# A change to a kernel

A Trainium2 kernel in raw Bass. Each change is traced through the code before it is run; then its result is given, and at the end why.

## The inputs

From the reference program:

~~~python
D_MODEL = 1024
BATCH = 1
SEQ = 1024
DEPTH = 1
DEC_BATCH = 8
DEC_SEQ = 1
PAST_LEN = 4096
PAGE_SIZE = 128
N_HEADS = 8
HEAD_DIM = 64
ATT_DIM = N_HEADS * HEAD_DIM
CONV_DIM = D_MODEL - ATT_DIM
CONV_GROUPS = 8
CONV_WIDTH = 3
Q_BLOCK = 128
EPS = 1e-6
SB_BIAS_INIT = -8.0
PROJ_WIDTHS = (CONV_DIM, CONV_DIM, CONV_DIM, CONV_DIM, ATT_DIM, ATT_DIM, ATT_DIM, ATT_DIM)
PROJ_DIM = 4 * CONV_DIM + 4 * ATT_DIM
kernel_name = "hymba_shortconv_stickbreaking_decode_step"
_drawn_inputs = setup_inputs
def setup_inputs(seed: int = 0) -> dict:
    key = jax.random.key(seed)
    ks = jax.random.split(key, 20)
    n_pages = PAST_LEN // PAGE_SIZE
    n_used = DEC_BATCH * n_pages
    n_pool = n_used + max(1, n_used // 4)
    f32 = jnp.float32
    D = D_MODEL
    page_table = jax.random.permutation(ks[0], n_pool)[:n_used].reshape(DEC_BATCH, n_pages).astype(jnp.int32)
    return {
        "x_prompt": jax.random.normal(ks[1], (BATCH, SEQ, D), f32),
        "x_sample": jax.random.normal(ks[2], (DEC_BATCH, DEC_SEQ, D), f32),
        "c_prompt": jax.random.normal(ks[3], (BATCH, D), f32),
        "c_sample": jax.random.normal(ks[4], (DEC_BATCH, D), f32),
        "cache_k": jax.random.normal(ks[5], (DEPTH, n_pool, PAGE_SIZE, N_HEADS, HEAD_DIM), f32),
        "cache_v": jax.random.normal(ks[6], (DEPTH, n_pool, PAGE_SIZE, N_HEADS, HEAD_DIM), f32),
        "state_conv": jax.random.normal(ks[7], (DEPTH, DEC_BATCH, CONV_WIDTH - 1, CONV_DIM), f32),
        "page_table": page_table,
        "w_ada": jax.random.normal(ks[8], (DEPTH, D, 3 * D), f32) * (0.5 * D ** -0.5),
        "b_ada": jax.random.normal(ks[9], (DEPTH, 3 * D), f32) * 0.02,
        "g_pre": 1.0 + 0.01 * jax.random.normal(ks[10], (DEPTH, D), f32),
        "w_in": jax.random.normal(ks[11], (DEPTH, D, PROJ_DIM), f32) * D ** -0.5,
        "conv_w": jax.random.normal(ks[12], (DEPTH, CONV_WIDTH, CONV_DIM), f32) * CONV_WIDTH ** -0.5,
        "g_conv": 1.0 + 0.01 * jax.random.normal(ks[13], (DEPTH, CONV_DIM), f32),
        "b_sb": SB_BIAS_INIT + 0.1 * jax.random.normal(ks[17], (DEPTH, N_HEADS), f32),
        "g_attn": 1.0 + 0.01 * jax.random.normal(ks[14], (DEPTH, ATT_DIM), f32),
        "w_out": jax.random.normal(ks[15], (DEPTH, CONV_DIM + ATT_DIM, D), f32) * (CONV_DIM + ATT_DIM) ** -0.5,
        "g_post": 1.0 + 0.01 * jax.random.normal(ks[16], (DEPTH, D), f32),
    }
def setup_inputs(seed=0):
    import zlib
    import numpy as np
    out = dict(_drawn_inputs(seed))
    spreads = {}
    factors = {'g_pre': 4.568, 'g_conv': 8.0, 'b_sb': 7.991, 'g_attn': 8.0, 'g_post': 8.0}
    for name, (base, spread) in spreads.items():
        noise = np.random.default_rng([zlib.crc32(name.encode()), seed]).standard_normal(out[name].shape)
        drawn = base * np.exp(spread * noise) if base else spread * noise
        out[name] = __import__('jax').numpy.asarray(drawn.astype(out[name].dtype))
    for name, factor in factors.items():
        out[name] = (out[name] * factor).astype(out[name].dtype)
    return out
~~~

## The kernel

This version passes the check below. Parts that the changes do not touch are left out, as marked.

~~~python
from contextlib import ExitStack
import concourse.bass as bass
from concourse import mybir
F32 = mybir.dt.float32
BF16 = mybir.dt.bfloat16
F32R = mybir.dt.float32r
I32 = mybir.dt.int32
ALU = mybir.AluOpType
ACT = mybir.ActivationFunctionType
AX_X = mybir.AxisListType.X
P = 128
D = 1024
KT = D // P
SEQ = 1024
TT = SEQ // P
NB = 8
NT = SEQ + NB
NTP = SEQ + 32
CH = NT // 3
HALF = 512
GROUPS = HALF // P
HD = 64
NH = 8
QC = 512
PAGES = 32
NPAIR = PAGES // 2
NQUAD = PAGES // 4
EPS = 1e-6
CLAMP = 40.0
HIDE = -2.0 ** 100
ADA_AT = (6, 14)
OUT_UNITS = 2 * (TT + 1)
WO_ORDER = [0, 4, 1, 5, 2, 6, 3, 7]
LAST_PV = NPAIR - 4
POOL_CONSTS = 9
SLOTS = 32
ACT_SET = "natural_log_exp_and_others"
Q_, K_, V_, GC_, GA_, HC_, CC_, BC_ = range(8)
PART = [4, 5, 6, 3, 7, 0, 2, 1]
PJ = 24
MS = 7
M_QB0, M_KN0, M_KN1, M_KNS, M_QB1, M_CUM0, M_CUM1 = range(MS)
UNITS = [(c, i, h) for c in range(2) for i in range(4 * c + 3, -1, -1) for h in range(2)]
NU = len(UNITS)
RUPD = [u for u, (c, i, h) in enumerate(UNITS) if i > 0]
R_BA, R_GP, R_CW, R_GC, R_GA, NPAR = 0, 16, 24, 36, 40, 44
LINKS = 10
def first_col(u):
    c, i, h = UNITS[u]
    return max(0, P * (i - 4 * c))
def quad_of(slot):
    for parity, slots in ((1, (1, 3, 5, 7, 8, 10, 12, 14)), (0, (20, 22, 24, 26, 27, 28, 30, 31))):
        if slot in slots:
            return parity, slots.index(slot)
    return 0, None
def stick_breaking_mixer(nc, x_prompt, x_sample, c_prompt, c_sample, cache_k, cache_v, state_conv,
# ... lines 57 to 60 left out
    with ctx:
        ctx.enter_context(nc.allow_non_contiguous_dma(reason="per-channel rows of 512 bytes"))
        def sb(name, shape, dt=F32):
            return ctx.enter_context(nc.sbuf_tensor(name, shape, dt))
        def sem(name):
            return ctx.enter_context(nc.semaphore(name))
# ... lines 67 to 85 left out
        av = sb("av", [P, 4, QC])
        later = sb("later", [P, 2, QC])
        later_hi = sb("later_hi", [P, QC], F32R)
        later_lo = sb("later_lo", [P, QC], F32R)
        qsP = sb("qsP", [P, HALF])
        qb = sb("qb", [P, 2, HALF])
# ... lines 92 to 129 left out
        ps = ctx.enter_context(nc.psum_tensor("ps", [P, 8, HALF], F32))
        Z, OB, PJB, DB, MB = 0, 3, 4, 6, 7
# ... lines 132 to 154 left out
        hi_ready = sem("hi_ready"); lo_ready = sem("lo_ready")
        later_hi_ready = sem("later_hi_ready"); later_lo_ready = sem("later_lo_ready")
        c_full = sem("c_full"); later_ready = sem("later_ready")
        a_ready = sem("a_ready"); pv_done = sem("pv_done")
        o_free = sem("o_free")
# ... lines 160 to 185 left out
        def wo(k):
            early = {WO_ORDER[0]: qT[:, :], WO_ORDER[1]: sp[:, :, :].rearrange("p h c -> p (h c)"),
                     WO_ORDER[2]: wsl[:, 0, :, :].rearrange("p k c -> p (k c)")}
            return early.get(k, hT[:, k, 0:D])
        def ma(t):
            return (gcb if t % 2 else gab)[:, 0:D]
        def mm_(t):
            return (hcb if t % 2 else bcb)[:, 0:D]
        def yo(t):
            return (ub if t % 2 else oT)[:, 0:D]
        def tmp_s(b, k):
            return tmp[:, 192 + 32 * b + 8 * k:200 + 32 * b + 8 * k]
        def ada_cols(lo, n):
            return adaA[:, lo:lo + n] if lo < 2048 else adaB[:, lo - 2048:lo - 2048 + n]
        w_v = w_in.rearrange("a (k p) (s g c) -> s g p (a k) c", p=P, s=8, g=GROUPS)
        N_SMALL = 9
        def run_groups(eng, body, last_differs=False):
            body(0, True, False)
            if last_differs:
                with eng.Fori(1, GROUPS - 1) as g:
                    body(g, False, False)
                body(GROUPS - 1, False, True)
            else:
                with eng.Fori(1, GROUPS) as g:
                    body(g, False, False)
        block = ctx.enter_context(nc.Block())
        @block.sync
        def _(sp_e):
            def bcast(ap, n):
                return ap.to_broadcast([P, n])
            ada_v = w_ada.rearrange("a (k p) (n c) -> n p (a k) c", p=P, c=HALF)
            x_v = x_prompt.rearrange("b (h t p) d -> h p (b t) d", p=P, h=2)
            ADA_FREE = {2: 1, 3: 2, 4: 3, 5: 4, 7: 5}
            def load_ada(n, src):
                if n >= 2:
                    sp_e.wait_ge(ada_ps, ADA_FREE[n])
                sp_e.dma_start(ada_slot[n % 2], src).then_inc(ada_full[n % 2], 16)
# ... lines 223 to 253 left out
            def pair_numbers(seq, r):
                _, numbers = nc.values_load_multi_w_load_instructions(
                    pages[0:1, bass.ds(seq * PAGES + (PAGES - 2 - r), 2)], engines=[mybir.EngineType.SP],
                    min_val=0, max_val=cache_k.shape[1] - 1)
                return numbers
            def load_pair(dst, cache, numbers, full):
                for j in range(2):
                    src = cache[0][bass.ds(numbers[1 - j], 1)].rearrange("a p h d -> (a p) (h d)")
                    sp_e.dma_start(dst[:, j, :], src).then_inc(full, 16)
            wo_v = w_out.rearrange("a (k p) n -> k p (a n)", p=P)
            def load_wo(k):
                sp_e.dma_start(wo(k), wo_v[k]).then_inc(wo_full[k], 16)
            def load_v(seq, rr, used):
                numbers = pair_numbers(seq, 2 * rr)
                if used is not None:
                    sp_e.wait_ge(v_used, used)
                load_pair(vring[:, rr % 4], cache_v, numbers, v_full[rr % 4])
# ... lines 271 to 294 left out
            def last_values(rrs):
                for rr in rrs:
                    load_v(NB - 1, rr, NQUAD * (NB - 1) + rr // 2 - 1)
            sp_e.wait_ge(z_full, NU * GROUPS)
            load_wo(WO_ORDER[0])
            sp_e.wait_ge(lo_ready, NU * GROUPS)
            load_wo(WO_ORDER[1])
            sp_e.wait_ge(pj_full, PJ * GROUPS - 3)
# ... lines 303 to 307 left out
            sp_e.wait_ge(prod_ready, 32 * GROUPS)
            xr_v = x_prompt.rearrange("b (t p) d -> t (b p) d", p=P)
            def load_residual(t):
                dst = kring[:, t % 4].rearrange("p j c -> p (j c)")
                if t < TT:
                    sp_e.dma_start(dst, xr_v[t]).then_inc(xr_full[t % 4], 16)
                else:
                    sp_e.dma_start(dst[0:NB, :], x_sample.rearrange("b l d -> (b l) d")).then_inc(xr_full[t % 4], 16)
            for t in range(4):
                load_residual(t)
                last_values(range(4 + 3 * t, 7 + 3 * t))
            sp_e.wait_ge(ms_free, MS * GROUPS)
            sp_e.wait_ge(pj_free, PJ * GROUPS)
            sp_e.dma_start(k_sample.rearrange("a b l h d -> (a b l) (h d)"), kS[:, :]).then_inc(out_done, 16)
            sp_e.dma_start(v_sample.rearrange("a b l h d -> (a b l) (h d)"), vS[:, :]).then_inc(out_done, 16)
            for t in range(TT + 1):
                sp_e.wait_ge(y_ready, t + 1)
                if t < TT:
                    sp_e.dma_start(y_prompt.rearrange("b (t p) d -> t (b p) d", p=P)[t], yo(t)).then_inc(y_out[t % 2], 16)
                else:
                    sp_e.dma_start(y_sample.rearrange("b l d -> (b l) d"), yo(t)[0:NB, :]).then_inc(y_out[t % 2], 16)
                if t + 4 <= TT:
                    load_residual(t + 4)
                if t == TT - 2:
                    sp_e.wait_ge(conv_sb, 1)
                    sp_e.dma_start(conv_sample[0, :, 1, :], om[0:NB, :]).then_inc(out_done, 16)
                    sp_e.dma_start(conv_prompt[0, 0], qb[0:2, 0, :]).then_inc(out_done, 16)
            sp_e.wait_ge(out_done, 16 * 5)
            sp_e.wait_ge(kout, 16 * GROUPS)
            sp_e.wait_ge(vout, 16 * GROUPS)
            sp_e.wait_ge(y_out[0], 16 * 5)
            sp_e.wait_ge(y_out[1], 16 * 4)
        @block.gpsimd
        def _(pool):
            pool.memset(ident[:, :], 0.0).then_inc(pool_const, 1)
            pool.memset(tri, -1.0).then_inc(pool_const, 1)
            pool.memset(half[:, :], -0.5).then_inc(pool_const, 1)
            pool.memset(unseen[:, :], HIDE).then_inc(pool_const, 1)
            pool.memset(ident_b[:, :], 0.0).then_inc(pool_const, 1)
            pool.wait_ge(pool_const, 5)
            pool.affine_select(out=ident[:, :], in_=ident[:, :], compare_op=ALU.not_equal, fill=1.0, base=0,
                               pattern=[[-1, P]], channel_multiplier=1).then_inc(pool_const, 1)
            pool.affine_select(out=tri, in_=tri, compare_op=ALU.is_ge, fill=0.0, base=0,
                               pattern=[[-1, P]], channel_multiplier=1).then_inc(pool_const, 1)
            pool.affine_select(out=unseen[:, :], in_=unseen[:, :], compare_op=ALU.is_ge, fill=0.0, base=0,
                               pattern=[[-1, P]], channel_multiplier=1).then_inc(pool_const, 1)
            pool.affine_select(out=ident_b[:, :], in_=ident_b[:, :], compare_op=ALU.not_equal, fill=1.0, base=0,
                               pattern=[[-1, P]], channel_multiplier=1).then_inc(pool_const, 1)
            pool.wait_ge(var_ready, 2)
            pool.tensor_tensor(rs[:, 0:TT], ss[:, 0:TT], half[:, 0:TT], ALU.pow).then_inc(rstd_ready, 1)
            pool.tensor_tensor(rs[0:NB, TT:TT + 1], ss[0:NB, TT:TT + 1], half[0:NB, 0:1], ALU.pow).then_inc(rstd_ready, 1)
            def body(g, first, last):
                for t in range(SLOTS):
                    if t % 16 == 0:
                        pool.wait_ge(ms_free, MS * g + (M_QB1 if t else M_QB0) + 1)
                    pool.wait_ge(k_full[t % 4], 32 * (8 * g + t // 4 + 1))
                    if not (first and t < 2):
                        pool.wait_ge(red_done, 32 * g + t - 1)
                    pool.tensor_tensor(
                        prod[:, t % 2].rearrange("p (j c) -> p j c", j=2), kring[:, t % 4],
                        qb[:, t // 16].unsqueeze(1).to_broadcast([P, 2, HALF]), ALU.mult).then_inc(prod_ready, 1)
                    if t - 10 in RUPD:
                        u = t - 10
                        pool.wait_ge(later_hi_ready, len(RUPD) * g + RUPD.index(u) + 1)
                        pool.tensor_tensor(later_lo[:, first_col(u):QC], later[:, UNITS[u][2], first_col(u):QC],
                                           later_hi[:, first_col(u):QC], ALU.subtract).then_inc(later_lo_ready, 1)
            run_groups(pool, body)
            pool.wait_ge(ss_var, 1)
            pool.tensor_tensor(rs[:, 0:16], ss[:, 0:16], half[:, 0:16], ALU.pow).then_inc(ss_rstd, 1)
            for t in range(TT + 1):
                n = P if t < TT else NB
                if t == TT - 1:
                    pool.wait_ge(ss_var, 2)
                    pool.tensor_tensor(rs[0:NB, 16:18], ss[0:NB, 16:18], half[0:NB, 0:2], ALU.pow).then_inc(ss_rstd, 1)
                pool.wait_ge(m_var, t + 1)
                pool.tensor_tensor(rs[0:n, 20 + t % 2:21 + t % 2], ss[0:n, 20 + t % 2:21 + t % 2],
                                   half[0:n, 0:1], ALU.pow).then_inc(m_rstd, 1)
        @block.scalar
        def _(act):
            def run(out, in_, func, done, **kw):
                nc.scalar.activation(out, in_, func, **kw).then_inc(done, 1)
            act.preload_act_table_set(ACT_SET)
            act.wait_ge(c_in, 32)
            run(cwk, cnat, ACT.Abs, c_act)
            act.wait_ge(c_act, 1)
            run(cwk, cwk, ACT.Exp, c_act, scale=-1.0)
            act.wait_ge(c_act, 2)
            run(cwk, cwk, ACT.Ln, c_act, bias=1.0)
            act.wait_ge(c_w, 1)
            run(cwk, cwk, ACT.Exp, c_act)
            for t in range(TT):
                if t % 4 == 0:
                    act.wait_ge(x_in[t // 4], 16)
                if t >= 2:
                    act.wait_ge(ssq, t - 1)
                run((tmp if t % 2 else hcb)[:, 0:D], xy[:, t, :], ACT.Square, ssq, accum_out=ss[:, t:t + 1])
            act.wait_ge(ssq, TT)
            act.wait_ge(small_in, 16 * N_SMALL)
            run(tmp[0:NB, 0:D], xs, ACT.Square, ssq, accum_out=ss[0:NB, TT:TT + 1])
            def ada_copy(n):
                act.wait_ge(ada_ps, n + 1)
                run(ada_cols(HALF * n, HALF), ps[:, PJB + n % 2, :], ACT.Copy, ada_copied)
            for n in range(2):
                ada_copy(n)
            for n in range(0, 2 * KT, 2):
                if n in ADA_AT:
                    ada_copy(2 + ADA_AT.index(n))
                act.wait_ge(xT_full, n + 1)
                run(hT[:, n // 2, 0:HALF], ps[:, n % 4, :], ACT.Copy, xT_act)
            act.wait_ge(qs_ps, 1)
            run(qsP[:, :], ps[:, DB, :], ACT.Copy, qs_copied, scale=HD ** -0.5)
            def gate_strips(n):
                act.wait_ge(ada_ps, 5 + n)
                run(ada_cols(HALF * (4 + n), HALF), ps[:, DB, :], ACT.Copy, ada_copied)
            def load_w(g, s):
                act.dma_start(wsl[:, s % 2, :, :], w_v[PART[s]][bass.ds(g, 1)].rearrange("a p k c -> (a p) k c"))\
                    .then_inc(w_full[s % 2], 16)
            def evac(g, first, last, m):
                act.wait_ge(pj_full, PJ * g + m + 1)
                if m % 3 == 2 and 2 <= m <= 17:
                    load_w(g, m // 3 + 2)
                if m in (20, 23) and not last:
                    load_w(g + 1, m // 3 - 6)
                src = ps[:, PJB + m % 2, :]
                if m < 3:
                    n = CH if m < 2 else SEQ - 2 * CH
                    cols = slice(CH * m, CH * m + n)
# ... lines 435 to 449 left out
            def silu_step(g, k, step):
                if step == 0:
                    act.wait_ge(pj_free, PJ * g + (15 if k else 12))
                    if k:
                        act.wait_ge(silu_done, 2 * g + 1)
                    run(tmp[:, :], (gab if k else gcb)[:, :], ACT.Abs, s_abs)
                elif step == 1:
                    act.wait_ge(s_abs, 2 * g + k + 1)
                    run(tmp[:, :], tmp[:, :], ACT.Exp, s_exp, scale=-1.0)
                else:
                    act.wait_ge(s_exp, 2 * g + k + 1)
                    run(tmp[:, :], tmp[:, :], ACT.Ln, s_ln, bias=1.0)
            def silu_end(g, k):
                act.wait_ge(s_min, 2 * g + k + 1)
                run(tmp[:, :], tmp[:, :], ACT.Exp, s_sig)
            def decode_ln(g, k):
                act.wait_ge(d_zx, 2 * g + k + 1)
                run(zx[:, :], zx[:, :], ACT.Exp, d_exp)
                act.wait_ge(d_exp, 2 * g + k + 1)
                run(zx[:, :], zx[:, :], ACT.Ln, d_ln, bias=1.0)
            def decode_a(g, k, first):
                act.wait_ge(d_t, 2 * g + k + 1)
                if not (first and k == 0):
                    act.wait_ge(v_used, 16 * g + NQUAD * k)
                run(apad[:, :, :], zb[:, :].rearrange("p (h r) -> p h r", h=NH), ACT.Exp, d_a)
            def body(g, first, last):
                act.preload_act_table_set(ACT_SET)
                for t in range(SLOTS + 1):
                    u = t - 8
                    if 0 <= u < NU:
                        lo, z = first_col(u), sp[:, u % 2, first_col(u):QC]
                        act.wait_ge(zc_ready, NU * g + u + 1)
                        run(z, z, ACT.Exp, exp_done)
                        act.wait_ge(exp_done, NU * g + u + 1)
                        run(z, z, ACT.Ln, ln_done, bias=1.0)
                    if 1 <= u <= NU:
                        v, lo = u - 1, first_col(u - 1)
                        head = UNITS[v][2]
                        act.wait_ge(c_full, NU * g + v + 1)
                        if not (first and v < 4):
                            act.wait_ge(pv_done, NU * g + v - 3)
                        run(av[:, v % 4, lo:QC], ps[:, Z + v % 3, lo:QC], ACT.Exp, a_ready,
                            bias=bsb[:, bass.ds(2 * g + head, 1)])
                    if 0 <= u < NU:
                        act.wait_ge(sp_ready, NU * g + u + 1)
                        run(sp_hi[:, u % 2, first_col(u):QC], z, ACT.Copy, hi_ready)
                    if u - 2 in RUPD:
                        w, lo = u - 2, first_col(u - 2)
                        act.wait_ge(later_ready, len(RUPD) * g + RUPD.index(w) + 1)
                        run(later_hi[:, lo:QC], later[:, UNITS[w][2], lo:QC], ACT.Copy, later_hi_ready)
                    if t < 8:
                        evac(g, first, last, t)
# ... lines 502 to 548 left out
        def _(v):
            links = [0]
            def link(ins, base=None):
                links[0] += 1
                ins.then_inc(step_dve, 1)
                v.wait_ge(step_dve, links[0] if base is None else base + links[0])
# ... lines 555 to 570 left out
            v.wait_ge(c_act, 3)
            v.scalar_tensor_tensor(cwk, cnat, 0.0, cwk, ALU.min, ALU.subtract).then_inc(c_w, 1)
            v.wait_ge(c_act, 4)
            v.tensor_tensor(cwk, cnat, cwk, ALU.mult).then_inc(c_silu, 1)
# ... lines 575 to 609 left out
            PRO = links[0]
# ... lines 611 to 623 left out
                v.tensor_tensor(gp[:, cols], gp[:, cols], bb[:, cols], ALU.mult)
                if n == 1:
                    v.memset(ssa[:, :], 0.0).then_inc(ssa_zero, 1)
                    v.wait_ge(ssa_zero, 1)
            def seq_q(g, k):
                if k == 0 and isinstance(g, int):
                    v.wait_ge(qs_copied, 1)
                v.tensor_scalar(qsel[:, :], qsP[:, :], e32[:, bass.ds(2 * g + k, 1)], None, ALU.mult)\
                    .then_inc(qsel_ready, 1)
            def seq_q_copy(g, k):
                v.wait_ge(ms_full, MS * g + (M_QB1 if k else M_QB0) + 1)
                v.tensor_copy(qb[:, k, :], ps[:, MB, :]).then_inc(ms_free, 1)
            def body(g, first, last):
                links[0] = 0
                base = PRO + g * LINKS
                def lk(ins):
                    link(ins, base)
                def decode_scores(k):
                    lk(v.tensor_tensor(zb[:, :].rearrange("p (h r) -> p h r", h=NH), zd[:, k],
                                       bsb[:, :].unsqueeze(2).to_broadcast([P, NH, PAGES]), ALU.add))
                    v.tensor_scalar(zx[:, :], zb[:, :], CLAMP, None, ALU.min).then_inc(d_zx, 1)
                def decode_softplus(k):
                    v.wait_ge(d_ln, 2 * g + k + 1)
                    v.tensor_tensor(spd[:, :], zb[:, :], zx[:, :], ALU.max).then_inc(d_sp, 1)
                def decode_log_weights(k):
                    v.wait_ge(ms_full, MS * g + (M_CUM1 if k else M_CUM0) + 1)
                    tot = ps[:, MB, 256:512].rearrange("p (h r) -> p h r", h=NH)
                    lk(v.tensor_copy(tsh[:, :, 1:PAGES], tot[:, :, 0:PAGES - 1]))
                    lk(v.tensor_tensor_scan(tsc[:, :], keep[:, :, :].rearrange("p h r -> p (h r)"),
                                            tsh[:, :, :].rearrange("p h r -> p (h r)"), 0.0, ALU.mult, ALU.add))
                    ins = v.tensor_tensor(zb[:, :], ps[:, MB, 0:256], zb[:, :], ALU.add)
                    ins.then_inc(ms_free, 1)
                    v.wait_ge(ms_free, MS * g + (M_CUM1 if k else M_CUM0) + 1)
                    v.tensor_tensor(zb[:, :], zb[:, :], tsc[:, :], ALU.add).then_inc(d_t, 1)
                def own_heads(parity):
                    seq = 2 * g - parity
                    v.wait_ge(v_used, NQUAD * (seq + 1))
                    v.tensor_tensor(om[:, :].rearrange("p (h d) -> p h d", h=NH),
                                    ps[:, DB, :].rearrange("p (h d) -> p h d", h=NH),
                                    e32[:, 0:NH].unsqueeze(2).to_broadcast([P, NH, HD]), ALU.mult).then_inc(d_om, 1)
                def own_heads_copy(parity):
                    seq = 2 * g - parity
                    v.wait_ge(d_oT, seq + 1)
                    v.tensor_copy(osT[:, :, bass.ds(seq, 1)], ps[:, DB, 0:GROUPS].unsqueeze(2)).then_inc(d_free, 1)
                seq_q(g, 0)
                seq_q_copy(g, 0)
                for t in range(SLOTS):
                    u = t - 8
                    if t == 17:
                        v.wait_ge(red_done, 32 * g + 16)
                        decode_scores(0)
                    if u >= 0:
                        c, i, h = UNITS[u]
                        lo = first_col(u)
                        v.wait_ge(z_full, NU * g + u + 1)
                        if not (first and u < 2):
                            v.wait_ge(lo_ready, NU * g + u - 1)
                        if u - 2 in RUPD:
                            v.wait_ge(later_ready, len(RUPD) * g + RUPD.index(u - 2) + 1)
                        v.tensor_scalar(sp[:, u % 2, lo:QC], ps[:, Z + u % 3, lo:QC], bsb[:, bass.ds(2 * g + h, 1)],
                                        CLAMP, ALU.add, ALU.min).then_inc(zc_ready, 1)
                    if t > 0:
                        reduce_pair(g, t - 1)
                    if u >= 0:
                        v.wait_ge(ln_done, NU * g + u + 1)
                        v.scalar_tensor_tensor(sp[:, u % 2, lo:QC], ps[:, Z + u % 3, lo:QC],
                                               bsb[:, bass.ds(2 * g + h, 1)], sp[:, u % 2, lo:QC],
                                               ALU.add, ALU.max).then_inc(sp_ready, 1)
                    if t == 18:
                        out_copy(g, 0)
                    if u >= 1:
                        add_later(g, u - 1, first)
                    if u >= 0:
                        if not (first and u < 2):
                            v.wait_ge(c_full, NU * g + u - 1)
                        v.wait_ge(hi_ready, NU * g + u + 1)
                        v.tensor_tensor(sp_lo[:, u % 2, lo:QC], sp[:, u % 2, lo:QC], sp_hi[:, u % 2, lo:QC],
                                        ALU.subtract).then_inc(lo_ready, 1)
                    if first and t in (6, 12):
                        gates(t // 12)
                    if t in (8, 9):
                        v.wait_ge(ms_full, MS * g + M_KN0 + t - 8 + 1)
                        v.tensor_copy(kN[:, 4 * (t - 8):4 * (t - 7), :],
                                      ps[:, MB, :].rearrange("p (t c) -> p t c", t=4)).then_inc(ms_free, 1)
                    if t == 10:
                        v.wait_ge(ms_full, MS * g + M_KNS + 1)
                        v.tensor_copy(kS[:, bass.ds(g * P, P)], ps[0:NB, MB, 0:P]).then_inc(ms_free, 1)
                    if t == 11:
                        seq_q(g, 1)
                    if t == 13:
                        seq_q_copy(g, 1)
                    if t in (17, 23):
                        silu_min(g, gcb if t == 17 else gab, t == 23)
                    if t in (19, 25):
                        silu_mul(g, gcb if t == 19 else gab, t == 25)
                    if t == 16 and not first:
                        own_heads(1)
                    if t == 17:
                        if not first:
                            own_heads_copy(1)
                        decode_softplus(0)
                    if t == 19:
                        decode_log_weights(0)
                reduce_pair(g, SLOTS - 1)
                v.wait_ge(red_done, 32 * g + 32)
                decode_scores(1)
                own_heads(0)
                v.wait_ge(pj_free, PJ * g + 21)
                lk(v.tensor_tensor(ub[:, 2:2 + NT], ub[:, 2:2 + NT], hcb[:, :], ALU.mult))
                decode_softplus(1)
                tap = lambda w: par[:, bass.ds(R_CW + 4 * w + g, 1)]
                lk(v.tensor_scalar(hcb[:, 0:SEQ], ub[:, 2:2 + SEQ], tap(2), None, ALU.mult))
                lk(v.scalar_tensor_tensor(hcb[:, 0:SEQ], ub[:, 1:1 + SEQ], tap(1), hcb[:, 0:SEQ], ALU.mult, ALU.add))
                lk(v.scalar_tensor_tensor(hcb[:, 0:SEQ], ub[:, 0:SEQ], tap(0), hcb[:, 0:SEQ], ALU.mult, ALU.add))
                out_copy(g, 1)
                own_heads_copy(0)
                decode_log_weights(1)
                v.scalar_tensor_tensor(yT[:, bass.ds(GROUPS + g, 1), :].rearrange("p a s -> p (a s)"), oT[:, :],
                                       par[:, bass.ds(R_GA + g, 1)], gab[:, 0:SEQ], ALU.mult, ALU.mult)
                v.tensor_copy(tail[:, bass.ds(g, 1), :].rearrange("p a s -> p (a s)"), ub[:, SEQ:SEQ + 2])
                v.tensor_copy(samp[:, 0, bass.ds(g, 1), :].rearrange("p a s -> p (a s)"), ub[:, 2 + SEQ:2 + NT])
                v.tensor_copy(samp[:, 2, bass.ds(g, 1), :].rearrange("p a s -> p (a s)"), gcb[:, SEQ:NT])
                v.tensor_copy(samp[:, 3, bass.ds(g, 1), :].rearrange("p a s -> p (a s)"), gab[:, SEQ:NT])
                v.wait_ge(pj_free, PJ * g + 24)
                v.tensor_copy(samp[:, 1, bass.ds(g, 1), :].rearrange("p a s -> p (a s)"), bcb[:, SEQ:NT])
                v.tensor_tensor(hcb[:, 0:SEQ], hcb[:, 0:SEQ], bcb[:, 0:SEQ], ALU.mult).then_inc(bconv_ready, 1)
                v.wait_ge(bconv_ready, g + 1)
                v.scalar_tensor_tensor(yT[:, bass.ds(g, 1), :].rearrange("p a s -> p (a s)"), hcb[:, 0:SEQ],
                                       par[:, bass.ds(R_GC + g, 1)], gcb[:, 0:SEQ], ALU.mult, ALU.mult)
                v.wait_ge(sq_done, 2 * g + 1)
                v.tensor_tensor(ssb[:, :], ssb[:, :], tmp[:, 0:SEQ], ALU.add)
                v.wait_ge(sq_done, 2 * g + 2)
                v.tensor_tensor(ssa[:, :], ssa[:, :], gab[:, 0:SEQ], ALU.add).then_inc(group_done, 1)
                v.wait_ge(group_done, g + 1)
                assert links[0] == LINKS, links
            def reduce_pair(g, t):
                v.wait_ge(prod_ready, 32 * g + t + 1)
                r = 2 * (t % 16)
                v.tensor_reduce(zd[:, t // 16, :, r:r + 2],
                                prod[:, t % 2].rearrange("p (j h d) -> p h j d", j=2, h=NH), AX_X, ALU.add)\
                    .then_inc(red_done, 1)
            def add_later(g, u, first):
                c, i, h = UNITS[u]
                lo, di = first_col(u), i - 4 * c
                if u not in RUPD:
                    return
                before = RUPD.index(u) - 1
                if before > 0:
                    v.wait_ge(later_lo_ready, len(RUPD) * g + before)
                elif not first:
                    v.wait_ge(later_lo_ready, len(RUPD) * g)
                fresh = P if di >= 0 else 0
                if fresh:
                    ins = v.tensor_copy(later[:, h, lo:lo + P], sp[:, u % 2, lo:lo + P])
                if lo + fresh < QC:
                    ins = v.tensor_tensor(later[:, h, lo + fresh:QC], later[:, h, lo + fresh:QC],
                                          sp[:, u % 2, lo + fresh:QC], ALU.add)
                ins.then_inc(later_ready, 1)
            def silu_min(g, x, k):
                v.wait_ge(s_ln, 2 * g + int(k) + 1)
                v.scalar_tensor_tensor(tmp[:, :], x[:, :], 0.0, tmp[:, :], ALU.min, ALU.subtract).then_inc(s_min, 1)
            def silu_mul(g, x, k):
                v.wait_ge(s_sig, 2 * g + int(k) + 1)
                v.tensor_tensor(x[:, :], x[:, :], tmp[:, :], ALU.mult).then_inc(silu_done, 1)
            def out_copy(g, c):
                v.wait_ge(pv_done, NU * g + (8 if c == 0 else NU))
                if c == 0:
                    v.wait_ge(kout, 16 * (g + 1))
                v.tensor_copy(oT[:, QC * c:QC * (c + 1)], ps[:, OB, :]).then_inc(o_free if c == 0 else ob_ready, 1)
                if c == 1:
                    v.wait_ge(ob_ready, g + 1)
            run_groups(v, body)
            links[0] = 0
            base = PRO + GROUPS * LINKS
            def lk(ins):
                link(ins, base)
            v.wait_ge(ss_ps, 1)
            v.tensor_scalar(ss[:, 0:16], ps[:, MB, 0:16], 1.0 / HALF, EPS, ALU.mult, ALU.add).then_inc(ss_var, 1)
            def last_sequence():
                v.wait_ge(v_used, NQUAD * NB)
                v.tensor_tensor(om[:, :].rearrange("p (h d) -> p h d", h=NH), ps[:, DB, :].rearrange("p (h d) -> p h d", h=NH),
                                e32[:, 0:NH].unsqueeze(2).to_broadcast([P, NH, HD]), ALU.mult).then_inc(d_om, 1)
            def decode_rows():
                v.wait_ge(d_oT, NB)
                v.tensor_copy(osT[:, :, NB - 1:NB], ps[:, DB, 0:GROUPS].unsqueeze(2)).then_inc(d_free, 1)
                v.wait_ge(d_free, NB)
                blk = lambda k: tmp[:, 32 * k:32 * k + 32].rearrange("p (g b) -> p g b", g=GROUPS)
                chan = lambda row: par[:, row:row + GROUPS].unsqueeze(2).to_broadcast([P, GROUPS, NB])
                lk(v.tensor_tensor(blk(2), stT[:, :, :, 0], chan(R_CW), ALU.mult))
                lk(v.tensor_tensor(blk(4), stT[:, :, :, 1], chan(R_CW + 4), ALU.mult))
                lk(v.tensor_tensor(blk(2), blk(2), blk(4), ALU.add))
                lk(v.tensor_tensor(blk(4), samp[:, 0], chan(R_CW + 8), ALU.mult))
                lk(v.tensor_tensor(blk(2), blk(2), blk(4), ALU.add))
                lk(v.tensor_tensor(blk(2), blk(2), samp[:, 1], ALU.mult))
                v.tensor_copy(blk(3), osT[:, :, :]).then_inc(e_w, 1)
                v.wait_ge(e_w, 1)
                lk(v.tensor_tensor(blk(4), blk(2), chan(R_GC), ALU.mult))
                lk(v.tensor_tensor(blk(5), blk(3), chan(R_GA), ALU.mult))
                v.tensor_tensor(blk(6), blk(4), samp[:, 2], ALU.mult).then_inc(e_ysT, 1)
                v.tensor_tensor(blk(7), blk(5), samp[:, 3], ALU.mult).then_inc(e_ysT, 1)
                v.wait_ge(conv_ps, 1)
                lk(v.tensor_copy(om[0:NB, :], ps[0:NB, DB, :]))
                v.tensor_copy(qb[0:2, 0, :], ps[0:2, MB, :]).then_inc(conv_sb, 1)
            def decode_mean():
                v.wait_ge(ss_ps, 2)
                v.tensor_scalar(ss[0:NB, 16:18], ps[0:NB, MB, 16:18], 1.0 / HALF, EPS, ALU.mult, ALU.add)\
                    .then_inc(ss_var, 1)
# ... lines 831 to 865 left out
        def _(pe):
            def mm(out, l, r, start, stop):
                return nc.tensor.matmul(out, l, r, start=start, stop=stop, skip_group_check=True)
# ... lines 869 to 880 left out
            def strips(bank, lhs, n):
                pe.wait_ge(ada_full[n % 2], 16 * (n // 2 + 1))
                for k in range(KT):
                    j = k % 4
                    last = mm(ps[32 * j:32 * j + 32, bank, :], lhs(k), ada_slot[n % 2][:, k, :], k < 4, k >= 4)
                return last
            def ada(n):
                if n >= 2:
                    pe.wait_ge(ada_copied, n - 1)
                strips(PJB + n % 2, lambda k: cT[:, k, :], n).then_inc(ada_ps, 1)
# ... lines 891 to 893 left out
            for n in range(2 * KT):
                if n in ADA_AT:
                    ada(2 + ADA_AT.index(n))
                if n >= 4:
                    pe.wait_ge(xT_dve if n % 2 else xT_act, (n - 4) // 2 + 1)
# ... lines 899 to 915 left out
            def gate_strips(n):
                if n:
                    pe.wait_ge(gate_step, 3)
                else:
                    pe.wait_ge(qs_copied, 1)
                strips(DB, lambda k: cT[:, k, :], 5 + 2 * n).then_inc(ada_ps, 1)
            def gate_sums(n):
                pe.wait_ge(ada_copied, 5 + n)
                mm(ps[0:NB, DB, :], e32[:, 1:9], ada_cols(2048 + HALF * n, HALF), True, True).then_inc(gate_ps, 1)
                pe.wait_ge(gate_step, 3 * n + 1)
                mm(ps[:, DB, :], e32[:, 0:1].to_broadcast([P, P]), ada_cols(2048 + HALF * n, HALF), True, True)\
                    .then_inc(gate_ps, 1)
            def body(g, first, last_):
                def project(m, part, chunk, ks=range(KT)):
                    if first and part == Q_:
                        pe.wait_ge(h_ready, 1 + KT * (chunk + 1))
                    if ks[0] == 0:
                        if chunk == 0:
                            pe.wait_ge(w_full[part % 2], 16 * (4 * g + part // 2 + 1))
                        if not (first and m < 2):
                            pe.wait_ge(pj_free, PJ * g + m - 1)
                    for k in ks:
                        last = mm(ps[:, PJB + m % 2, 0:CH], wsl[:, part % 2, k, :], hT[:, k, CH * chunk:CH * (chunk + 1)],
                                  k == 0, k == KT - 1)
                    if ks[-1] == KT - 1:
                        last.then_inc(pj_full, 1)
                def values(m):
# ... lines 943 to 955 left out
                def misc_ready(n):
                    if not (first and n == 0):
                        pe.wait_ge(ms_free, MS * g + n)
                def spread_q(k):
                    misc_ready(M_QB1 if k else M_QB0)
                    pe.wait_ge(qsel_ready, 2 * g + k + 1)
                    mm(ps[:, MB, :], ones[:, :], qsel[:, :], True, True).then_inc(ms_full, 1)
                def cumulate(k):
                    misc_ready(M_CUM1 if k else M_CUM0)
                    pe.wait_ge(d_sp, 2 * g + k + 1)
                    mm(ps[:, MB, 0:256], ntri[:, :].bitcast(F32), spd[:, :], True, True)
                    mm(ps[:, MB, 256:512], nones[:, :].bitcast(F32), spd[:, :], True, True).then_inc(ms_full, 1)
                def page_values(t):
                    parity, quad = quad_of(t)
                    if quad is None or (first and parity == 1):
                        return
                    value_quad(2 * g - parity, quad)
                def own_heads_T(parity):
                    pe.wait_ge(d_om, 2 * g - parity + 1)
                    heads_T(2 * g - parity)
                def scores(u):
                    c, i, _ = UNITS[u]
                    lo = first_col(u)
                    if u == 0:
                        pe.wait_ge(pj_free, PJ * g + 6)
                    if not (first and u == 0):
                        pe.wait_ge(a_ready, NU * g + u - 1)
                    for h in range(2):
                        rows_ = slice(HD * h, HD * (h + 1))
                        z = mm(ps[:, Z + (u + h) % 3, lo:QC], kT[rows_, P * i:P * (i + 1)],
                               qT[rows_, QC * c + lo:QC * (c + 1)], True, False)
                        if i < 4 * c:
                            z.then_inc(z_full, 1)
                    if i >= 4 * c:
                        for h in range(2):
                            mm(ps[:, Z + (u + h) % 3, lo:lo + P], ident_b[:, :], unseen[:, :], False, False)\
                                .then_inc(z_full, 1)
                def suffix(u):
                    c, i, h = UNITS[u]
                    lo, di = first_col(u), i - 4 * c
                    seen = min(QC, lo + (P if di >= 0 else 0))
                    pe.wait_ge(hi_ready, NU * g + u + 1)
                    mm(ps[:, Z + u % 3, lo:QC], ntri[:, :], sp_hi[:, u % 2, lo:QC], False, False)
                    if seen < QC:
                        pe.wait_ge(later_hi_ready, len(RUPD) * g + RUPD.index(u - 2) + 1)
                        mm(ps[:, Z + u % 3, seen:QC], nones[:, :], later_hi[:, seen:QC], False, False)
                        pe.wait_ge(later_lo_ready, len(RUPD) * g + RUPD.index(u - 2) + 1)
                        mm(ps[:, Z + u % 3, seen:QC], nones[:, :], later_lo[:, seen:QC], False, False)
                    pe.wait_ge(lo_ready, NU * g + u + 1)
                    mm(ps[:, Z + u % 3, lo:QC], ntri[:, :], sp_lo[:, u % 2, lo:QC], False, True).then_inc(c_full, 1)
                def outputs(u):
                    c, i, _ = UNITS[u]
                    lo = first_col(u)
                    pe.wait_ge(a_ready, NU * g + u + 2)
                    if u == 0:
                        pe.wait_ge(pj_free, PJ * g + 8)
                        if not first:
                            pe.wait_ge(ob_ready, g)
                    if u == 8:
                        pe.wait_ge(o_free, g + 1)
                    for h in range(2):
                        mm(ps[HD * h:HD * (h + 1), OB, lo:QC], vN[:, i, HD * h:HD * (h + 1)],
                           av[:, (u + h) % 4, lo:QC], i == 4 * c + 3, i == 0).then_inc(pv_done, 1)
                def key_rows(n):
                    misc_ready(M_KN0 + n)
                    if n < 2:
                        for j in range(4):
                            last = nc.tensor.transpose(ps[:, MB, P * j:P * (j + 1)],
                                                       kT[:, P * (4 * n + j):P * (4 * n + j + 1)], ident[:, :])
                    else:
                        last = nc.tensor.transpose(ps[0:NB, MB, 0:P], kT[:, SEQ:NT], ident[:, :])
                    last.then_inc(ms_full, 1)
                for t in range(8):
                    if t < 3:
                        project(t, Q_, t)
                    elif t < 6:
                        project(t, K_, t - 3)
                    else:
                        values(t)
                    if t == 2:
                        spread_q(0)
                    if first and t == 4:
                        gate_strips(0)
                    if first and t == 6:
                        gate_sums(0)
                    page_values(t)
                values(8)
                for t in range(8, SLOTS + 2):
                    u = t - 8
                    if u % 2 == 0 and u >= 4:
                        outputs(u - 4)
                    page_values(t)
                    if u < NU:
                        if u % 2 == 0:
                            scores(u)
                        m = 9 + u // 2
                        ks = range(0, 4) if u % 2 == 0 else range(4, 8)
                        part, chunk = GC_ + (m - 9) // 3, (m - 9) % 3
                        project(m, part, chunk, ks[0:2])
                    else:
                        project(21 + u - NU, BC_, u - NU)
                    if 1 <= u <= NU:
                        suffix(u - 1)
                    if u < NU:
                        project(m, part, chunk, ks[2:4])
                    if t == 19:
                        cumulate(0)
                    if t in (8, 9, 10):
                        key_rows(t - 8)
                    if first and t == 9:
                        gate_strips(1)
                    if first and t == 12:
                        gate_sums(1)
                    if t == 12:
                        spread_q(1)
                    if t == 17 and not first:
                        own_heads_T(1)
                outputs(NU - 2)
                project(23, BC_, 2)
                own_heads_T(0)
                cumulate(1)
            def value_quad(seq, quad):
                if quad == 0:
                    pe.wait_ge(d_a, seq + 1)
                    if not (isinstance(seq, int) and seq == 0):
                        pe.wait_ge(d_free, seq)
                for rr in (2 * quad, 2 * quad + 1):
                    pe.wait_ge(v_full[rr % 4], v_fill(seq, rr))
                for j in range(4):
                    rr = 2 * quad + j // 2
                    last = mm(ps[32 * j:32 * j + NH, DB, :], apad[:, :, 4 * quad + j], vring[:, rr % 4, j % 2, :],
                              quad == 0, quad == NQUAD - 1)
                last.then_inc(v_used, 1)
            def v_fill(seq, rr):
                return 32 * (4 * seq + rr // 4 + 1)
            def heads_T(seq):
                for c in range(GROUPS):
                    last = mm(ps[:, DB, c:c + 1], om[:, P * c:P * (c + 1)], ones[:, 0:1], True, True)
                last.then_inc(d_oT, 1)
            run_groups(pe, body)
            def conv_rows():
                pe.wait_ge(d_free, NB)
                for c in range(GROUPS):
                    nc.tensor.transpose(ps[0:NB, DB, P * c:P * (c + 1)], samp[:, 0, c, :], ident[:, :])
                pe.wait_ge(ss_var, 1)
                for c in range(GROUPS):
                    last = nc.tensor.transpose(ps[0:2, MB, P * c:P * (c + 1)], tail[:, c, :], ident[:, :])
                last.then_inc(conv_ps, 1)
            def decode_sums():
                pe.wait_ge(conv_sb, 1)
                pe.wait_ge(e_exp, 1)
                for b in range(2):
                    for c in range(GROUPS):
                        last = mm(ps[0:NB, MB, 16 + b:17 + b], tmp[:, 32 * b + 8 * c:32 * b + 8 * c + 8], ones[:, 0:1],
                                  c == 0, c == GROUPS - 1)
                last.then_inc(ss_ps, 1)
            def out_unit(n, ks):
                t, j = divmod(n, 2)
                rows_ = P if t < TT else NB
                for k in ks:
                    for b in range(2):
                        if n == 0:
                            pe.wait_ge(wo_full[GROUPS * b + k], 16)
                        lhs = yT[:, GROUPS * b + k, P * t:P * (t + 1)] if t < TT else tmp_s(b, k)
                        last = mm(ps[0:rows_, 2 * (n % 3) + b, :], lhs, wo(GROUPS * b + k)[:, HALF * j:HALF * (j + 1)],
                                  k == 0, k == GROUPS - 1)
                if k == GROUPS - 1:
                    last.then_inc(m_ps, 1)
# ... lines 1124 to 1153 left out
_INS = ["x_prompt", "x_sample", "c_prompt", "c_sample", "cache_k", "cache_v", "state_conv", "page_table",
        "w_ada", "b_ada", "g_pre", "w_in", "conv_w", "g_conv", "b_sb", "g_attn", "w_out", "g_post"]
_OUTS = [(1, SEQ, D), (NB, 1, D), (1, 1, SEQ, NH, HD), (1, 1, SEQ, NH, HD), (1, 1, 2, HALF),
         (1, NB, 1, NH, HD), (1, NB, 1, NH, HD), (1, NB, 2, HALF)]
def kernel(**inputs):
# ... lines 1159 to 1165 left out
    for name in _INS:
        a = _np.ascontiguousarray(inputs[name])
        arrays[f"in_{name}_dram"] = a
        args.append(nc.dram_tensor(f"in_{name}_dram", a.shape, _mybir.dt.from_np(a.dtype), kind="ExternalInput").ap())
    for i, shape in enumerate(_OUTS):
        args.append(nc.dram_tensor(f"out_{i}_dram", shape, _mybir.dt.float32, kind="ExternalOutput").ap())
    stick_breaking_mixer(nc, *args)
    r = _run(nc, [arrays], core_ids=[0])
    return tuple(r.results[0][f"out_{i}_dram"] for i in range(len(_OUTS)))
~~~

## The check

Each version is built for the chip and then run in the instruction-level simulator with its race detector on. The run must end, and the outputs must be finite and agree with the reference within bounds. A version can fail by a data race, a semaphore race, a deadlock, NaN or inf, wrong values, a read of memory that it has not written, or a refusal by the build. The simulator fills memory that was never written with NaN and refuses most reads of bytes that still belong to an earlier tile. The race detector takes semaphore waits and drains, with what follows from them, as order. Queue order serves between TensorE's matmuls and transposes, except in the row-tile case below; on another engine it does not order a compute instruction's write after an earlier compute instruction's read, whatever the distance. It also counts as data races, when nothing orders them, two engines on one PSUM bank and 32-partition quadrant, reads included; two matmuls from different row tiles of one tiling mode into one bank and quadrant; and two Pool instructions in which different Q7 cores both read or both write the same 16 partitions, the cores being counted from each operand's start partition. A wait on an engine's compute instruction covers its earlier compute instructions. Most reads of SBUF or PSUM bytes last written under another tensor's name are refused, padding included.

## Change 1, to the kernel above

~~~diff
--- before.py
+++ after.py
@@ -366,11 +366,6 @@
                     pool.tensor_tensor(
                         prod[:, t % 2].rearrange("p (j c) -> p j c", j=2), kring[:, t % 4],
                         qb[:, t // 16].unsqueeze(1).to_broadcast([P, 2, HALF]), ALU.mult).then_inc(prod_ready, 1)
-                    if t - 10 in RUPD:
-                        u = t - 10
-                        pool.wait_ge(later_hi_ready, len(RUPD) * g + RUPD.index(u) + 1)
-                        pool.tensor_tensor(later_lo[:, first_col(u):QC], later[:, UNITS[u][2], first_col(u):QC],
-                                           later_hi[:, first_col(u):QC], ALU.subtract).then_inc(later_lo_ready, 1)
             run_groups(pool, body)
             pool.wait_ge(ss_var, 1)
             pool.tensor_tensor(rs[:, 0:16], ss[:, 0:16], half[:, 0:16], ALU.pow).then_inc(ss_rstd, 1)
@@ -682,6 +677,8 @@
                             v.wait_ge(later_ready, len(RUPD) * g + RUPD.index(u - 2) + 1)
                         v.tensor_scalar(sp[:, u % 2, lo:QC], ps[:, Z + u % 3, lo:QC], bsb[:, bass.ds(2 * g + h, 1)],
                                         CLAMP, ALU.add, ALU.min).then_inc(zc_ready, 1)
+                    if u - 2 in RUPD:
+                        later_rest(g, u - 2)
                     if t > 0:
                         reduce_pair(g, t - 1)
                     if u >= 0:
@@ -762,6 +759,14 @@
                 v.tensor_reduce(zd[:, t // 16, :, r:r + 2],
                                 prod[:, t % 2].rearrange("p (j h d) -> p h j d", j=2, h=NH), AX_X, ALU.add)\
                     .then_inc(red_done, 1)
+            def later_rest(g, u):
+                lo = first_col(u)
+                v.wait_ge(later_hi_ready, len(RUPD) * g + RUPD.index(u) + 1)
+                if RUPD.index(u) >= 1:
+                    w = next(w for w in range(RUPD[RUPD.index(u) - 1] + 2, NU))
+                    v.wait_ge(c_full, NU * g + w)
+                v.tensor_tensor(later_lo[:, lo:QC], later[:, UNITS[u][2], lo:QC],
+                                later_hi[:, lo:QC], ALU.subtract).then_inc(later_lo_ready, 1)
             def add_later(g, u, first):
                 c, i, h = UNITS[u]
                 lo, di = first_col(u), i - 4 * c
~~~

### Trace

1. The diff, hunk by hunk.
- Hunk 1 (Pool `body`): removes the wait on `later_hi_ready` and the subtract `later - later_hi -> later_lo` with its `later_lo_ready` increment.
- Hunk 2 (Vector `body`): calls `later_rest(g, u - 2)` after the clamp that increments `zc_ready`, before `reduce_pair(g, t - 1)`.
- Hunk 3: defines `later_rest`: waits on `later_hi_ready` and `c_full`, then the same subtract on Vector, incrementing `later_lo_ready`. Touches SBUF `later`, `later_hi`, `later_lo`; no new buffer, no PSUM.

2. Constants. `UNITS`: c=0 gives i=3..0 (u=0..7), c=1 gives i=7..0 (u=8..23), so NU=24, matching t=8..31 and u=t-8. `RUPD` drops i=0: u=0..5 (index 0..5) and u=8..21 (index 6..19), length 20. The old Pool condition `t - 10 in RUPD` and the new `u - 2 in RUPD` name the same slot. `later_rest(g, x)` runs in Vector slot u=x+2, for u=2..7 and 10..23; x=21 gives t=31, inside `range(SLOTS)`. So `later_lo_ready` still gains 20 per group, all from one engine.

3. The `c_full` value. `next(w for w in range(prev + 2, NU))` is simply prev+2, and prev is at most 20, so the range is never empty. x=1: prev=0, w=2. x=5: w=6. x=8: prev=5, w=7. x=21: prev=20, w=22. For consecutive units w = x+1 = u-1. `suffix(k)` increments `c_full` once, in order, so it leaves the count at 24g+k+1. A wait for 24g+w therefore covers `suffix(0)` to `suffix(w-1)`, that is up to `suffix(u-2)`.

4. Who reads `later_lo`. `suffix(k)` reads `later_lo[:, seen:QC]` when `seen < QC`, after `later_lo_ready >= 20g + RUPD.index(k-2) + 1`. k=0,1: di=3, lo=384, seen=512, no read. k=2,3: lo=256, seen=384. k=4,5: lo=128, seen=256. k=6,7: lo=0, seen=128. k=8,9: no read. k=10..15 repeat the pattern; k=16..23 have di<0, seen=0. The value from `later_rest(x)` is read by `suffix(x+2)`, so the value from prev is read by `suffix(prev+2)` = `suffix(w)`. Its completion is `c_full` = 24g+w+1, one more than the new line waits for. Does some other wait order the overwrite after `suffix(w)`?

5. The other wait in `later_rest` is `later_hi_ready >= 20g+index+1`, the Scalar copy for x in Scalar slot u=x+2. Earlier in that same slot Scalar runs `act.wait_ge(c_full, NU * g + v + 1)` with v=u-1, which is 24g+u and means `suffix(u-1)` = `suffix(x+1)` is complete. The copy `run(later_hi[...], ...)` issues after that wait. For x=1: Scalar slot u=3 waits `c_full >= 24g+3`, covering `suffix(2)`, the reader of x=0's value in columns 384:512; the Vector write covers 384:512. For x=8: slot 10 waits for 24g+10, beyond `suffix(7)`. For x=21: slot 23 waits for 24g+23, covering `suffix(22)`. For x=0, g≥1: slot 2 waits for 24g+2, beyond the previous group's `suffix(23)`. The write-after-read on `later_lo` is closed through `later_hi_ready`, and the short `c_full` wait is only redundant.

6. That chain carries a cost: `later_rest(g, u-2)` in Vector slot u now needs `suffix(u-1)` finished and the Scalar copy of slot u done. Does either depend on something Vector issues later? `suffix(u-1)` waits on `hi_ready` for unit u-1 (Scalar slot u-1, earlier), on `lo_ready` for unit u-1 (Vector slot u-1, earlier) and, where it reads `later_lo`, on `later_hi_ready` for u-3 (Scalar slot u-1, earlier) and `later_lo_ready` for u-3 (`later_rest` in slot u-1, earlier). That side is free.

7. The Scalar side. Order within Scalar slot u: wait `zc_ready`, Exp, Ln; wait `c_full`, Exp into `av`; `act.wait_ge(sp_ready, NU * g + u + 1)`, copy to `sp_hi`; then wait `later_ready` and the `later_hi` copy for u-2. So `later_hi_ready` for unit u-2 is incremented only behind the wait for `sp_ready >= 24g+u+1`. `sp_ready` is incremented by one printed line only, the Vector `scalar_tensor_tensor(... ALU.add, ALU.max).then_inc(sp_ready, 1)`, once per slot. In Vector slot u that line stands after `later_rest(g, u - 2)`: clamp, `later_rest`, `reduce_pair`, wait `ln_done`, then the max.

8. First trip with numbers: g=0, t=10, u=2, x=0.
- Vector has finished slots u=0 and u=1, so `sp_ready`=2. In slot 2 it waits `later_ready >= 1` (met by `add_later(g, 0)` in slot 1), issues the clamp (`zc_ready`=3), and enters `later_rest(0, 0)`: `wait_ge(later_hi_ready, 1)`.
- Scalar in slots u=0,1 has `u - 2` = -2, -1, not in `RUPD`, so `later_hi_ready`=0. In slot 2 it runs Exp and Ln (`ln_done`=3), passes `c_full >= 2` once `suffix(1)` ends, writes `av`, and reaches `wait_ge(sp_ready, 3)`.
- The third `sp_ready` increment lies behind Vector's wait; the first `later_hi_ready` increment lies behind Scalar's wait. The Trainium skill, page "PSUM — Partial Sum Buffer", states that the ScalarE and VectorE queues are strict FIFO, so neither engine passes its wait. The cycle holds on every schedule. The same shape stands at a middle trip (u=12: `later_hi_ready` 9 against `sp_ready` 13) and the last (g=3, u=23: 80 against 96), but the run stops at the first.

9. Why the passing version had no such cycle: the `later_hi_ready` wait sat on Pool, which produces neither `sp_ready` nor anything Scalar slot u needs first; Vector waited on `later_lo_ready` only for older units, in `add_later`.

10. Remaining places, briefly. The removed Pool block takes one wait with it, `later_hi_ready`; Pool's product keeps `ms_free`, `k_full` and `red_done`, which order `qb`, `kring` and `prod`. The read of `later` follows Vector's own wait on `later_ready` for u-2, and `later_hi[:, lo:QC]` is written by the copy waited for, over the same columns. The overwrite of `later[:, h]` in `add_later(g, u)` waits `later_lo_ready >= 20g+index-1`, the subtract for unit u-2 of the same head, so it stays ordered. Operands: both inputs are SBUF from partition 0, one quadrant; Vector already writes `sp_lo` from `sp` and `sp_hi` in this form, but the declarations of those are left out, so acceptance of the F32R operands on Vector is not shown. Before the stall, `later_lo` is neither written nor read: `suffix(2)` waits on it. The tails of the Scalar `body` and `evac` are left out; they come after the copy in each slot.

11. Weighing. The short `c_full` wait is closed by Scalar's `c_full` wait, so no race precedes the stall. A refusal over F32R on Vector has no printed line to support it. The cycle between `wait_ge(later_hi_ready, 1)` on Vector and `wait_ge(sp_ready, 3)` on Scalar is certain, in the first group at t=10. The forecast is a deadlock there.

Verdict before the run: it deadlocks (chance of passing: 2 in 100).

### Result

The version deadlocked.

~~~text
DeadlockException: Deadlock detected!
simulate(): machine quiescent with 38 timeline(s) still parked — deadlock:
  core 0 I-10754: parked on SemWait { wait: SyncWait { sync_type: semaphore, id: 155, ant_name: Some("hi_ready"), wait_mode: sem_ge_imm, wait_value: Some(3), wait_reg: None }, receive_overhead_ns: 29 }
  core 0 I-13166: parked on SemWait { wait: SyncWait { sync_type: semaphore, id: 164, ant_name: Some("prod_ready"), wait_mode: sem_ge_imm, wait_value: Some(12), wait_reg: None }, receive_overhead_ns: 0 }
  core 0 I-4999: parked on SemWait { wait: SyncWait { sync_type: semaphore, id: 165, ant_name: Some("red_done"), wait_mode: sem_ge_imm, wait_value: Some(10), wait_reg: None }, receive_overhead_ns: 35 }
  core 0 I-5617: parked on SemWait { wait: SyncWait { sync_type: semaphore, id: 154, ant_name: Some("sp_ready"), wait_mode: sem_ge_imm, wait_value: Some(3), wait_reg: None }, receive_overhead_ns: 8 }
[cut]
~~~

## Trying a fix

Step 8 found this. `I-5617`, waiting for `sp_ready` 3, is Scalar in slot u=2, and `I-10754` is `suffix(2)` behind it at `hi_ready` 3. The printed list is cut. `later_rest` must follow its slot's `sp_ready` increment; after `lo_ready`, `hi_ready` is already awaited.

~~~diff
--- before.py
+++ after.py
@@ -678,6 +678,4 @@
                         v.tensor_scalar(sp[:, u % 2, lo:QC], ps[:, Z + u % 3, lo:QC], bsb[:, bass.ds(2 * g + h, 1)],
                                         CLAMP, ALU.add, ALU.min).then_inc(zc_ready, 1)
-                    if u - 2 in RUPD:
-                        later_rest(g, u - 2)
                     if t > 0:
                         reduce_pair(g, t - 1)
@@ -697,4 +695,6 @@
                         v.tensor_tensor(sp_lo[:, u % 2, lo:QC], sp[:, u % 2, lo:QC], sp_hi[:, u % 2, lo:QC],
                                         ALU.subtract).then_inc(lo_ready, 1)
+                    if u - 2 in RUPD:
+                        later_rest(g, u - 2)
                     if first and t in (6, 12):
                         gates(t // 12)
~~~

After `lo_ready`, the `later_hi` copy needs only `add_later` from the previous slot, and `suffix(u - 1)` needs only earlier Vector work. Counts stay at 20 per group, and `add_later` still waits for the same head's subtract. Scalar's `c_full` wait keeps the overwrite of `later_lo` behind its reader. Left-out reuse of buffers and a fault hidden by the stall remain small risks. Chance of passing: 92 in 100.

The patched version passed the check.

The pass confirms the patch: it cures the fault and keeps the whole change, with the subtract on Vector. It gives up issuing it ahead of `reduce_pair`. "`suffix(u - 1)` needs only earlier Vector work" is false: it also needs Scalar's `hi_ready`, and `later_hi_ready` where it reads `later_lo`. "The `later_hi` copy needs only `add_later` from the previous slot" holds only because it is said of the place after `lo_ready`: in Scalar's queue the copy also stands behind that slot's waits for `c_full`, `pv_done` and `sp_ready`, all passed once `hi_ready` is given. `v.wait_ge(c_full, NU * g + w)` still asks one too few and is redundant. The patched version was not run on a chip.

## Why change 1 failed

The rule comes from the code: two in-order engines deadlock when each waits for an increment queued behind the other's wait. The Trainium skill, page "PSUM — Partial Sum Buffer", states that these two queues are strict FIFO, so a chip would hang too (not run). Vector's own wait is not in the printed part of the messages. Its place is read from the others: Scalar at `sp_ready` 3 has passed the clamp's `zc_ready` 3, and Pool at `red_done` 10 shows that `reduce_pair(g, 9)` is not done, though Pool had already issued the product that it needs. Between the two stands only `later_rest`. Before the change the wait stood on Pool and held back only the subtract behind it and Pool's work from t=11 on, while Vector reached its `sp_ready` increment needing `prod_ready` 10, already given.

The trace in hindsight. The forecast was right. Steps 7 and 8 decided it. The counts of steps 2 to 5 and 8 (20 per group, 9 against 13, 80 against 96) recount correctly. Step 9 overstates: Scalar slot u does depend on Pool, through `prod_ready`, which `reduce_pair(g, t - 1)` needs ahead of the `sp_ready` increment, and through `later_lo_ready` for unit u-3, which `suffix(u - 1)` needs where it reads `later_lo`; the passing kernel is free of the cycle because Pool issues both before its wait in slot t. Step 10's "unit u-2" does not hold at u=8 and u=9, where the subtracts covered are those up to units 4 and 5, still the same head. Its count does not hold at u=0, where the code waits for 20g in later groups and not at all in the first. Its "`suffix(2)` waits on it" is also not exact: `suffix(2)` stops earlier, at `hi_ready` 3, as the messages show. Step 10 left open whether the build accepts F32R operands on Vector; the failing version reached the simulator, so the build accepted them. Step 5's ordering of the `later_lo` overwrite through Scalar's `c_full` wait did not run in the failing version, where no subtract executed. It did in the patched version, which keeps the short `c_full` wait and passed with the race detector on. No second fault showed, and the trace named none.

To carry over. When an instruction moves to another engine together with its wait, read the producer's queue up to the awaited increment and list every wait on the way. None may need, directly or through another engine, an increment that the new engine issues after the moved wait.
